# Rescheduling of the expert layer's tail: sparse-token dots and sums, the output turn, and the hand-over of weights and norm tiles to the next layer

A Trainium2 kernel in raw Bass, reviewed for correctness before it was run.

## The reference

~~~python
import math
import jax, jax.numpy as jnp
from jax import lax
import numpy as np
D_MODEL = 1024
BATCH = 1
SEQ = 256
DEPTH = 2
CHUNK = 64
Q_BLOCK = 128
HEAD_DIM = 64
EPS = 1e-6
ROPE_THETA = 500000.0
ROPE_DIMS = HEAD_DIM // 4
A_HEADS = 4
A_VDIM = 2 * HEAD_DIM
B_HEADS = 8
B_LEFT_CHUNKS = 8
B_BAND = (B_LEFT_CHUNKS + 1) * CHUNK
REL_CLIP = 128
C_HEADS = 8
BRANCH_WIDTH = 512
N_BRANCH = 3
PEER_HEADS = 8
N_KEYS = 128
N_EXPERTS = N_KEYS * N_KEYS
PEER_QDIM = 256
PEER_HALF = PEER_QDIM // 2
PEER_TOPK = 16
PEER_TOKEN_BLOCK = 128
A_QK_W = A_HEADS * 2 * HEAD_DIM
A_V_W = A_HEADS * A_VDIM
B_W = B_HEADS * HEAD_DIM
C_W = C_HEADS * HEAD_DIM
GATE_W = N_BRANCH * D_MODEL
SPLIT_SIZES = (A_QK_W, A_QK_W, A_V_W, B_W, B_W, B_W, C_W, C_W, C_W, GATE_W)
SPLIT_POINTS = tuple(int(v) for v in np.cumsum(SPLIT_SIZES)[:-1])
IN_COLS = sum(SPLIT_SIZES)
kernel_name = 'hybrid_diff_band_stickbreak_peer'
def rms_norm(x, g):
    xf = x.astype(jnp.float32)
    y = xf * lax.rsqrt(jnp.mean(xf * xf, axis=-1, keepdims=True) + EPS)
    return (y * g.astype(jnp.float32)).astype(x.dtype)
def rope_tables(seq):
    inv = 1.0 / (ROPE_THETA ** (jnp.arange(0, ROPE_DIMS, 2, dtype=jnp.float32) / ROPE_DIMS))
    ang = jnp.arange(seq, dtype=jnp.float32)[:, None] * inv[None, :]
    return jnp.cos(ang), jnp.sin(ang)
def apply_partial_rope(x, cos, sin):
    half = ROPE_DIMS // 2
    x1, x2, xp = x[..., :half], x[..., half:ROPE_DIMS], x[..., ROPE_DIMS:]
    c = cos.astype(x.dtype)
    s = sin.astype(x.dtype)
    return jnp.concatenate([x1 * c - x2 * s, x2 * c + x1 * s, xp], axis=-1)
def diff_attention(q, k, v, lam, subln_g, lam_init):
    B, H, _, S, d = q.shape
    nb = S // Q_BLOCK
    qb = jnp.moveaxis(q.reshape(B, H, 2, nb, Q_BLOCK, d), 3, 0)
    key_chunk = jnp.arange(S) // CHUNK
    scale = d ** -0.5
    def one_block(args):
        qblk, i = args
        s = jnp.einsum('bhcqd,bhckd->bhcqk', qblk, k).astype(jnp.float32) * scale
        q_chunk = (i * Q_BLOCK + jnp.arange(Q_BLOCK)) // CHUNK
        mask = key_chunk[None, :] <= q_chunk[:, None]
        s = jnp.where(mask, s, -jnp.inf)
        p = jax.nn.softmax(s, axis=-1)
        w = p[:, :, 0] - lam * p[:, :, 1]
        return jnp.einsum('bhqk,bhkv->bhqv', w.astype(v.dtype), v)
    o = lax.map(one_block, (qb, jnp.arange(nb)))
    o = jnp.moveaxis(o, 0, 2).reshape(B, H, S, v.shape[-1])
    return rms_norm(o, subln_g) * (1.0 - lam_init)
def chunk_band_attention(q, k, v, rel_bias):
    B, H, S, d = q.shape
    nc = S // CHUNK
    qc = q.reshape(B, H, nc, CHUNK, d)
    def band(t):
        tc = t.reshape(B, H, nc, CHUNK, d)
        tp = jnp.pad(tc, ((0, 0), (0, 0), (B_LEFT_CHUNKS, 0), (0, 0), (0, 0)))
        return jnp.concatenate([tp[:, :, j:j + nc] for j in range(B_LEFT_CHUNKS + 1)], axis=3)
    kb, vb = band(k), band(v)
    s = jnp.einsum('bhcqd,bhckd->bhcqk', qc, kb).astype(jnp.float32) * (d ** -0.5)
    qi = jnp.arange(CHUNK)[:, None]
    m = jnp.arange(B_BAND)[None, :]
    dist = qi + B_LEFT_CHUNKS * CHUNK - m
    rel_idx = jnp.clip(dist, -REL_CLIP, REL_CLIP) + REL_CLIP
    bias = rel_bias[:, rel_idx].astype(jnp.float32)
    valid = (jnp.arange(nc)[:, None] + (jnp.arange(B_BAND) // CHUNK)[None, :] - B_LEFT_CHUNKS) >= 0
    s = jnp.where(valid[None, None, :, None, :], s + bias[None, :, None], -jnp.inf)
    p = jax.nn.softmax(s, axis=-1)
    o = jnp.einsum('bhcqk,bhckd->bhcqd', p.astype(vb.dtype), vb)
    return o.reshape(B, H, S, d)
def stick_breaking_attention(q, k, v):
    B, H, S, d = q.shape
    nb = S // Q_BLOCK
    qb = jnp.moveaxis(q.reshape(B, H, nb, Q_BLOCK, d), 2, 0)
    key_pos = jnp.arange(S)
    scale = d ** -0.5
    def one_block(args):
        qblk, i = args
        z = jnp.einsum('bhqd,bhkd->bhqk', qblk, k).astype(jnp.float32) * scale
        q_pos = i * Q_BLOCK + jnp.arange(Q_BLOCK)
        strict = key_pos[None, :] < q_pos[:, None]
        log_keep = jnp.where(strict, jax.nn.log_sigmoid(-z), 0.0)
        later = lax.cumsum(log_keep, axis=3, reverse=True) - log_keep
        a = jnp.where(strict, jnp.exp(jax.nn.log_sigmoid(z) + later), 0.0)
        return jnp.einsum('bhqk,bhkd->bhqd', a.astype(v.dtype), v)
    o = lax.map(one_block, (qb, jnp.arange(nb)))
    return jnp.moveaxis(o, 0, 2).reshape(B, H, S, d)
def peer(xn, wq, subkeys, u, v):
    B, S, D = xn.shape
    T = B * S
    xt = xn.reshape(T, D)
    q = (xt @ wq).reshape(T, PEER_HEADS, 2, PEER_HALF)
    s = jnp.einsum('thpc,phnc->thpn', q, subkeys).astype(jnp.float32)
    top_s, top_i = lax.top_k(s, PEER_TOPK)
    cand_s = top_s[:, :, 0, :, None] + top_s[:, :, 1, None, :]
    cand_i = top_i[:, :, 0, :, None] * N_KEYS + top_i[:, :, 1, None, :]
    best_s, best_pos = lax.top_k(cand_s.reshape(T, PEER_HEADS, PEER_TOPK * PEER_TOPK), PEER_TOPK)
    expert = jnp.take_along_axis(cand_i.reshape(T, PEER_HEADS, PEER_TOPK * PEER_TOPK), best_pos, axis=-1)
    g = jax.nn.softmax(best_s, axis=-1)
    nb = T // PEER_TOKEN_BLOCK
    def one_block(args):
        xb, eb, gb = args
        ub = u[eb]
        hid = jax.nn.gelu(jnp.einsum('td,thkd->thk', xb, ub), approximate=False)
        vb = v[eb]
        return jnp.einsum('thk,thkd->td', (gb * hid).astype(vb.dtype), vb)
    out = lax.map(one_block, (xt.reshape(nb, PEER_TOKEN_BLOCK, D),
                              expert.reshape(nb, PEER_TOKEN_BLOCK, PEER_HEADS, PEER_TOPK),
                              g.reshape(nb, PEER_TOKEN_BLOCK, PEER_HEADS, PEER_TOPK)))
    return out.reshape(B, S, D)
def setup_inputs(seed: int = 0) -> dict:
    key = jax.random.key(seed)
    ks = jax.random.split(key, 20)
    nrm = lambda k, shape, sc: jax.random.normal(k, shape, jnp.float32) * sc
    gain = lambda k, shape: 1.0 + 0.02 * jax.random.normal(k, shape, jnp.float32)
    return {
        'x': nrm(ks[0], (BATCH, SEQ, D_MODEL), 1.0),
        'norm1_g': gain(ks[1], (DEPTH, D_MODEL)),
        'w_in': nrm(ks[2], (DEPTH, D_MODEL, IN_COLS), D_MODEL ** -0.5),
        'a_qnorm_g': gain(ks[3], (DEPTH, HEAD_DIM)),
        'a_knorm_g': gain(ks[4], (DEPTH, HEAD_DIM)),
        'lam_q1': nrm(ks[5], (DEPTH, HEAD_DIM), 0.1),
        'lam_k1': nrm(ks[6], (DEPTH, HEAD_DIM), 0.1),
        'lam_q2': nrm(ks[7], (DEPTH, HEAD_DIM), 0.1),
        'lam_k2': nrm(ks[8], (DEPTH, HEAD_DIM), 0.1),
        'a_subln_g': gain(ks[9], (DEPTH, A_VDIM)),
        'b_qnorm_g': gain(ks[10], (DEPTH, HEAD_DIM)),
        'b_knorm_g': gain(ks[11], (DEPTH, HEAD_DIM)),
        'b_rel_bias': nrm(ks[12], (DEPTH, B_HEADS, 2 * REL_CLIP + 1), 0.1),
        'w_branch': nrm(ks[13], (DEPTH, N_BRANCH, BRANCH_WIDTH, D_MODEL), BRANCH_WIDTH ** -0.5),
        'w_out': nrm(ks[14], (DEPTH, D_MODEL, D_MODEL), D_MODEL ** -0.5),
        'norm2_g': gain(ks[15], (DEPTH, D_MODEL)),
        'peer_wq': nrm(ks[16], (DEPTH, D_MODEL, PEER_HEADS * PEER_QDIM), D_MODEL ** -0.5),
        'peer_subkeys': nrm(ks[17], (DEPTH, 2, PEER_HEADS, N_KEYS, PEER_HALF), PEER_HALF ** -0.5),
        'peer_u': nrm(ks[18], (DEPTH, N_EXPERTS, D_MODEL), D_MODEL ** -0.5),
        'peer_v': nrm(ks[19], (DEPTH, N_EXPERTS, D_MODEL), PEER_HEADS ** -0.5),
    }
def reference(x, norm1_g, w_in, a_qnorm_g, a_knorm_g, lam_q1, lam_k1, lam_q2, lam_k2,
              a_subln_g, b_qnorm_g, b_knorm_g, b_rel_bias, w_branch, w_out, norm2_g,
              peer_wq, peer_subkeys, peer_u, peer_v):
    B, S, D = x.shape
    cos, sin = rope_tables(S)
    for layer in range(DEPTH):
        lam_init = 0.8 - 0.6 * math.exp(-0.3 * layer)
        h = rms_norm(x, norm1_g[layer])
        proj = h @ w_in[layer]
        (aq, ak, av, bq, bk, bv, cq, ck, cv, gl) = jnp.split(proj, SPLIT_POINTS, axis=-1)
        aq = jnp.transpose(aq.reshape(B, S, A_HEADS, 2, HEAD_DIM), (0, 2, 3, 1, 4))
        ak = jnp.transpose(ak.reshape(B, S, A_HEADS, 2, HEAD_DIM), (0, 2, 3, 1, 4))
        av = jnp.transpose(av.reshape(B, S, A_HEADS, A_VDIM), (0, 2, 1, 3))
        aq = apply_partial_rope(rms_norm(aq, a_qnorm_g[layer]), cos, sin)
        ak = apply_partial_rope(rms_norm(ak, a_knorm_g[layer]), cos, sin)
        lam = (jnp.exp(jnp.sum(lam_q1[layer].astype(jnp.float32) * lam_k1[layer].astype(jnp.float32)))
               - jnp.exp(jnp.sum(lam_q2[layer].astype(jnp.float32) * lam_k2[layer].astype(jnp.float32)))
               + lam_init)
        ya = diff_attention(aq, ak, av, lam, a_subln_g[layer], lam_init)
        ya = jnp.transpose(ya, (0, 2, 1, 3)).reshape(B, S, A_V_W)
        to_heads = lambda t, nh: jnp.transpose(t.reshape(B, S, nh, HEAD_DIM), (0, 2, 1, 3))
        bq = rms_norm(to_heads(bq, B_HEADS), b_qnorm_g[layer])
        bk = rms_norm(to_heads(bk, B_HEADS), b_knorm_g[layer])
        yb = chunk_band_attention(bq, bk, to_heads(bv, B_HEADS), b_rel_bias[layer])
        yb = jnp.transpose(yb, (0, 2, 1, 3)).reshape(B, S, B_W)
        yc = stick_breaking_attention(to_heads(cq, C_HEADS), to_heads(ck, C_HEADS), to_heads(cv, C_HEADS))
        yc = jnp.transpose(yc, (0, 2, 1, 3)).reshape(B, S, C_W)
        branches = jnp.stack([ya, yb, yc], axis=2)
        up = jnp.einsum('bsnw,nwd->bsnd', branches, w_branch[layer])
        gates = jax.nn.sigmoid(gl.reshape(B, S, N_BRANCH, D).astype(jnp.float32)).astype(up.dtype)
        merged = jnp.sum(gates * up, axis=2)
        x = x + merged @ w_out[layer]
        h2 = rms_norm(x, norm2_g[layer])
        x = x + peer(h2, peer_wq[layer], peer_subkeys[layer], peer_u[layer], peer_v[layer])
    return x
_drawn_inputs = setup_inputs
def setup_inputs(seed=0):
    import zlib
    import numpy as np
    out = dict(_drawn_inputs(seed))
    spreads = {}
    factors = {'b_qnorm_g': 4.161, 'b_knorm_g': 4.197}
    for name, (base, spread) in spreads.items():
        noise = np.random.default_rng([zlib.crc32(name.encode()), seed]).standard_normal(out[name].shape)
        drawn = base * np.exp(spread * noise) if base else spread * noise
        out[name] = __import__('jax').numpy.asarray(drawn.astype(out[name].dtype))
    for name, factor in factors.items():
        out[name] = (out[name] * factor).astype(out[name].dtype)
    return out
~~~

## The kernel before

This version passed the check below.

Parts that the change does not touch are left out, as marked.

~~~python
import math
from contextlib import ExitStack
import numpy as np
import concourse.bass as bass
from concourse import mybir
D, T, LAYERS = 1024, 256, 2
P = 128
TT = T // P
KC = D // P
HD = 64
A_HEADS, B_HEADS, C_HEADS = 4, 8, 8
PEER_HEADS, KEYS, TOPK = 8, 128, 16
REL = 128
SLOTS, SLOT = 4, 1024
N_QKV, N_GATE, N_BR, N_OUT, N_WQ = 36, 24, 12, 8, 16
N_STREAM = N_QKV + N_GATE + N_BR + N_OUT + N_WQ
PAIRS = KEYS // 2
EARLY = 24
FILL = PAIRS - EARLY
N_EARLY = 2 * EARLY
N_LAYER = N_STREAM + 4 * PAIRS
N_U = N_EARLY + 2 * FILL
N_POOL = N_U + SLOTS
N_DVE = N_LAYER - N_POOL
SPARSE = 32
DENSE = T - SPARSE
PARTS = P // SPARSE
GROUPS = DENSE // 4
RING = 4 * SPARSE // 32 - 1
GATHERS = 2 * SPARSE
STEPS = list(range(11, FILL - 1, 3))
STEPS += [FILL + 2 + i for i in range(SPARSE - len(STEPS))]
FIRST_SUM = STEPS[-1] + 3 - FILL
STEPS += [FILL + FIRST_SUM + i for i in range(SPARSE)]
DOUBLED = [(u * (GROUPS - FILL + 1)) // (FILL - 4) for u in range(FILL)]
def groups_of(pair):
    extra = min(DOUBLED[pair], GROUPS - FILL + 1)
    two = pair and extra > min(DOUBLED[pair - 1], GROUPS - FILL + 1)
    last = pair + extra
    return [(e, n) for e, n in (((0, last - 1), (1, last)) if two else ((1, last),)) if n < GROUPS]
PAIR_OF = {n: pair for pair in range(FILL) for _, n in groups_of(pair)}
BUILT = [4 * sum(1 for n in PAIR_OF if PAIR_OF[n] <= pair) for pair in range(FILL)]
ROUNDS = N_LAYER // SLOTS
N_USED = 27 + 18 + 6 + 6
UP_ORDER = (2, 0, 1)
BLOCKS = (6, 7, 0, 1, 3, 4, 8, 2, 5)
STEP_SLOTS = (2, 1) * 8
STEP_FROM = [sum(STEP_SLOTS[:i]) for i in range(17)]
EPS = 1e-6
SCALE = HD ** -0.5
NEG = -1e30
C_N1, C_N2, C_SUB, C_LAMI, C_OML, C_COS, C_SIN = 0, 8, 16, 17, 18, 19, 35
C_GAIN, C_LAM = 51, 307
C_HEAD = 563
N_PAR = 567
TOK, VV, QKT, GATE, YT, MRG, BIAS, SCR = 0, 6144, 9216, 15360, 21504, 24576, 26624, 28672
ROPE, LAMW, PAR, MASKS = MRG, MRG + 256, SCR + 3072, SCR + 3072 + 608
SRING, PTR, YSQ, YAN, UPT = 0, 1536, 2560, 3584, 4608
PQT, SSB, CAND, EQ, TOPV, TOPI, TOPF, BV, BEST_D = (
# ... lines 60 to 65 left out
class Count:
    def __init__(self):
        self.n = 0
    def one(self, ins):
        self.n += 1
def pool_v(pair, e):
    return N_U + 2 * pair + e
def dve_v(pair, e):
    return N_STREAM + 2 * (pair - 2) + e
def build(nc, x_in, stream, w_u, w_v, subk, params, bias_in, u_rows, gain_rows, out):
    F = mybir.dt.float32
    FR = mybir.dt.float32r
    U32 = mybir.dt.uint32
    BF = mybir.dt.bfloat16
    ALU = mybir.AluOpType
    ACT = mybir.ActivationFunctionType
    AX = mybir.AxisListType
    ctx = ExitStack()
    with ctx:
        def sb(name, shape, dt=F):
            return ctx.enter_context(nc.sbuf_tensor(name, shape, dt))
        def sem(name):
            return ctx.enter_context(nc.semaphore(name))
        def overlay(*tensors):
            with ExitStack() as region:
                return [region.enter_context(nc.sbuf_tensor(n, shape, dt)) for n, shape, dt in tensors]
# ... lines 92 to 123 left out
        ps = ctx.enter_context(nc.psum_tensor("ps", [P, 8, 512], F))
# ... lines 125 to 170 left out
        G = view(0, KEYS, DENSE)
# ... lines 172 to 207 left out
        outT_ready = Signal(sem("outT_ready"), 4)
        outT_mm = Signal(sem("outT_mm"), 4)
        xs_loaded = Signal(sem("xs_loaded"), 16 * PARTS)
        gain_loaded = Signal(sem("gain_loaded"), 16)
        rows_known = Signal(sem("rows_known"), 1)
        gathered = [Signal(sem(f"gathered{b}"), 16 * len(range(b, GATHERS, RING))) for b in range(RING)]
        g_taken = Signal(sem("g_taken"), GATHERS)
        hid_gelu = Signal(sem("hid_gelu"), 1)
        wgt_hi = Signal(sem("wgt_hi"), PAIRS - 2)
        diag_ready = Signal(sem("diag_ready"), 1)
        spread_mm = Signal(sem("spread_mm"), 1)
        spread_ready = Signal(sem("spread_ready"), 1)
        renormed = Signal(sem("renormed"), 4)
        squared = Signal(sem("squared"), 4)
        rstd_ready = Signal(sem("rstd_ready"), 4)
        normT_mm = Signal(sem("normT_mm"), 8)
        gained = Signal(sem("gained"), 8)
        hT_hi_ready = Signal(sem("hT_hi_ready"), 12)
        hT_ready = Signal(sem("hT_ready"), 12)
# ... lines 227 to 314 left out
        def score_bank(i):
            return 2 if i else 4
        def fill_key(pair):
            return KEYS - N_EARLY - 2 * (pair + 1)
        def block_end(i, second):
# ... lines 320 to 329 left out
        @block.sync
        def _(sp):
            def load_x(n):
                sp.dma_start(x_tile(n), x_in[:, n % 2, (n // 2) * 512:(n // 2 + 1) * 512]).then_inc(x_ready[n].sem, 16)
            def load(layer, n, slot, source, signal=w_ready):
                sp.wait_ge(signal.sem, signal.at(layer, n))
                sp.sem_inc(seen_sp, 1)
                sp.dma_start(raw[:, slot, :], source).then_inc(w_loaded[slot].sem, 16)
            for layer in range(LAYERS):
                def load_stream(r, k, first=False):
                    load(layer, r * SLOTS + (min(k - 1, 0) if first else k + 1 - SLOTS), k,
                         stream[bass.ds(r * SLOTS + (layer * N_STREAM + k), 1), :, :].rearrange("a p n -> p (a n)"))
                for k in range(SLOTS):
                    if layer == 0 and k < 2:
                        load_x(2 * k)
                        load_x(2 * k + 1)
                    if layer and k >= 2:
                        sp.wait_ge(early_ready.sem, early_ready.at(layer, 0))
                    load_stream(0, k, first=True)
                with sp.Fori(1, N_STREAM // SLOTS) as r:
                    for k in range(SLOTS):
                        load_stream(r, k)
                def load_u(j, n, slot, signal=w_ready):
                    load(layer, n, slot, w_u[bass.ds(j + layer * KEYS, 1), :, :].rearrange("a p n -> p (a n)"), signal)
                def load_v(j, n, slot, signal=w_ready):
                    load(layer, n, slot, w_v[bass.ds(layer, 1), :, bass.ds(j, 1), :].rearrange(
                        "a p b n -> p (a b n)"), signal)
                for i in range(SLOTS):
# ... lines 358 to 376 left out
            for n in range(4):
                sp.wait_ge(x_ready[n].sem, x_ready[n].at(LAYERS, 16))
                sp.dma_start(out[:, n % 2, (n // 2) * 512:(n // 2 + 1) * 512], x_tile(n)).then_inc(stored, 16)
            sp.wait_ge(stored, 64)
        @block.gpsimd
        def _(pool):
# ... lines 383 to 392 left out
            own.one(nc.gpsimd.iota(iota[:], pattern=[[1, P]], base=0, channel_multiplier=0,
                                     allow_small_or_imprecise_dtypes=True).then_inc(pool_chain, 1))
            pool.wait_ge(pool_chain, own.n)
            pool.sem_inc(constants, 1)
# ... lines 397 to 399 left out
            with pool.Fori(0, LAYERS) as layer:
# ... lines 401 to 403 left out
                def inverse_root(dst, src, count, wait_for, n, ready):
                    pool.wait_ge(wait_for.sem, wait_for.at(layer, n))
                    pool.sem_inc(seen_pool, 1)
                    own.one(nc.gpsimd.tensor_scalar(dst, src, 1.0 / count, EPS, ALU.mult, ALU.add).then_inc(pool_chain, 1))
                    pool.wait_ge(pool_chain, own.n)
                    nc.gpsimd.tensor_tensor(dst, dst, half_neg[:, 0:dst.shape[-1]], ALU.pow
# ... lines 410 to 421 left out
                nc.gpsimd.tensor_tensor(bias[:], bias[:],
                                        blockmask[:].unsqueeze(1).broadcast_to([P, B_HEADS, 2 * P]),
                                        ALU.add).then_inc(bias_ready.sem, 1)
                for i in range(8):
                    inverse_root(qk_rs[:, i, :], qk_ss[:, i, :], HD, ss_ready, i + 1, qkrs_ready)
# ... lines 427 to 430 left out
                def split_e(n, slot):
                    pool.wait_ge(hi_ready.sem, hi_ready.at(layer, N_STREAM + n + 1))
                    pool.sem_inc(seen_pool, 1)
                    nc.gpsimd.tensor_tensor(w_lo[:, slot, :], raw[:, slot, :], w_hi[:, slot, :].bitcast(F), ALU.subtract
                                            ).then_inc(early_ready.sem, 1)
                def gather(q):
                    table, s = (u_rows, q) if q < SPARSE else (w_v.rearrange("l p k n -> (l p k) n"), q - SPARSE)
                    if q >= RING:
                        pool.wait_ge(g_taken.sem, g_taken.at(layer, q - RING + 1))
                        pool.sem_inc(seen_pool, 1)
                    nc.gpsimd.indirect_dma_start(
                        out=ring[q % RING], out_offset=None, in_=table,
                        in_offset=bass.IndirectOffsetOnAxis(ap=row_of[:, s:s + 1], axis=0)
                        ).then_inc(gathered[q % RING].sem, 16)
                with pool.Fori(0, N_EARLY // SLOTS) as r:
                    for i in range(SLOTS):
                        pool.wait_ge(hi_ready.sem, hi_ready.at(layer, r * SLOTS + (N_STREAM + i + 1)))
                        pool.sem_inc(seen_pool, 1)
                        nc.gpsimd.tensor_tensor(w_lo[:, i, :], raw[:, i, :], w_hi[:, i, :].bitcast(F), ALU.subtract
                                                ).then_inc(early_ready.sem, 1)
                asked = RING
                for pair in range(FILL):
# ... lines 453 to 458 left out
                        for q in range(RING):
                            gather(q)
                    while pair > 4 and asked < GATHERS and STEPS[asked - RING] + 2 <= pair:
                        gather(asked)
                        asked += 1
                for pair in range(PAIRS):
                    if pair < 2:
                        for e in range(2):
                            split_e(N_U + 2 * pair + e, 2 * pair + e)
                    while asked < GATHERS and STEPS[asked - RING] + 2 <= FILL + pair:
                        gather(asked)
                        asked += 1
                pool.wait_ge(pool_chain, own.n)
                pool.sem_clear(pool_chain)
                own.n = 0
        @block.tensor
        def _(pe):
            mm = nc.tensor.matmul
            for s in (v_mm, g_mm):
                pe.sem_inc(s.sem, s.start)
            def product(out_, left, right, start, stop, group=False):
                mm(out_, left[0], right[0], start=start, stop=False, skip_group_check=group)
                mm(out_, left[0], right[1], start=False, stop=False, skip_group_check=group)
# ... lines 482 to 491 left out
            def transposes(dst, src, count):
                for q in range(count):
                    last = nc.tensor.transpose(dst[:, q * P:(q + 1) * P], src[:, q * P:(q + 1) * P], ident[:])
                return last
            def norm_transposes(done, tiles):
                for n in tiles:
                    done(n)
                    transposes(ps[:, n, :], x_tile(n), 4).then_inc(normT_mm.sem, 1)
            def x_there(n, layer=0):
                pe.wait_ge(x_ready[n].sem, x_ready[n].at(layer, 16))
            norm_transposes(x_there, (0, 1))
            for layer in range(LAYERS):
                def spread():
                    pe.wait_ge(masks_ready.sem, masks_ready.at(layer, 1))
                    pe.wait_ge(diag_ready.sem, diag_ready.at(layer, 1))
                    mm(ps[:, 0, 0:T], ones, diag[:].rearrange("p t q -> p (t q)"), start=True, stop=True
                       ).then_inc(spread_mm.sem, 1)
                def by_token(lhs, bank, n0, signal, first_wait, lhs_wait=lambda k, t: None, after=lambda k: None):
                    for k in range(4):
                        pe.wait_ge(w_ready.sem, w_ready.at(layer, n0 + k + 1))
# ... lines 512 to 516 left out
                                last = product(ps[:, bank(t), :],
                                               [a[:, 2 * k + kc, t * P:(t + 1) * P] for a in lhs],
                                               [w[:, (n0 + k) % SLOTS, kc * 512:(kc + 1) * 512] for w in (w_hi, w_lo)],
                                               start=(k == 0 and kc == 0), stop=(k == 3 and kc == 1))
                            if k == 3:
                                last.then_inc(signal.sem, 1)
                        if k < 3:
                            last.then_inc(w_used.sem, 1)
                        after(k)
                norm_transposes(lambda n: x_there(n, layer), (2,))
                def h_wait(k, t):
                    if k % 2 == 0:
                        pe.wait_ge(hT_ready.sem, hT_ready.at(layer, k + t + 1))
                def side_tile(n, ten, t):
                    bank = 4 + (n % 4 if n < 10 else n % 2)
                    if n >= 10:
                        pe.wait_ge(side_ev.sem, side_ev.at(layer, max(10, n - 1)))
                    transposes(ps[:, bank, :], tok[:, ten, t, :], 4).then_inc(side_mm.sem, 1)
                def c_transposes(ten):
# ... lines 536 to 603 left out
                }
                for cb in range(9):
                    def bank_free(t):
                        if cb >= 2:
                            pe.wait_ge(qkv_ev.sem, qkv_ev.at(layer, 2 * cb + t - 3))
                    def after_slot(k):
                        for work, which in between.get(4 * cb + k, ()):
                            work(which)
                        if 4 * cb + k == 0:
                            norm_transposes(lambda n: x_there(n, layer), (3,))
                    by_token((hT_hi, hT_lo), lambda t: 2 * (cb % 2) + t, 4 * cb, qkv_mm, bank_free,
                             h_wait if cb == 0 else lambda k, t: None, after_slot)
                def gate_slot(n):
                    cb, k = n // 4, n % 4
                    slot = N_QKV + n
                    if n == 0:
                        pe.wait_ge(yc_ready.sem, yc_ready.at(layer, 2))
                    pe.wait_ge(w_ready.sem, w_ready.at(layer, slot + 1))
                    for t in range(TT):
# ... lines 623 to 779 left out
                def fill_slot(u, k, e):
                    pe.wait_ge(early_ready.sem, early_ready.at(layer, u * 2 + (N_EARLY + e + 1)))
                    for kc in range(KC):
                        last = product(ps[:, 2 + k, e * DENSE:(e + 1) * DENSE],
# ... lines 784 to 787 left out
                def fill_pair(u, k, groups):
                    pe.wait_ge(fill_used.sem, fill_used.at(layer, u - 1))
                    for e in range(2):
                        fill_slot(u, k, e)
                        for at, n, hot_at in groups:
                            if at == e:
                                gate_group(n, hot_at)
                pe.wait_ge(early_gelu.sem, early_gelu.at(layer, EARLY - 1))
                fill_slot(0, 0, 0)
                fill_slot(0, 0, 1)
                gate_group(0, 0)
                pe.wait_ge(early_gelu.sem, early_gelu.at(layer, EARLY))
                pe.sem_inc(seen_pe, 1)
                for u in range(1, FILL):
                    fill_pair(u, u % 2, [(e, n, n % 2) for e, n in groups_of(u)])
                def expert_chunk(k, e, c, first=False):
                    dims = slice(c * P, (c + 1) * P)
                    mm(ps[:, c, 0:2 * DENSE], w_hi[:, 2 * k + e, dims], wgt[:, k, e, :, :].rearrange("p a b -> p (a b)"),
# ... lines 806 to 810 left out
                for e in range(2):
                    pe.wait_ge(early_ready.sem, early_ready.at(layer, pool_v(0, e) + 1))
                    for c in (0, 1, 4, 5, 6, 7):
                        expert_chunk(0, e, c, first=(e == 0))
                pe.wait_ge(fill_used.sem, fill_used.at(layer, FILL))
                pe.sem_inc(seen_pe, 1)
                for e in range(2):
# ... lines 818 to 831 left out
                expert_out(PAIRS - 2, 0, w_ready, dve_v(PAIRS - 2, 0))
                pe.wait_ge(wgt_ready.sem, wgt_ready.at(layer, PAIRS))
                pe.wait_ge(w_ready.sem, w_ready.at(layer, N_DVE))
                def out_transposes(n):
                    pe.wait_ge(outT_ready.sem, outT_ready.at(layer, n + 1))
                    for c in (2 * n, 2 * n + 1):
                        last = transposes(ps[:, c, :], outT[:, c, :], 2)
                    last.then_inc(outT_mm.sem, 1)
                for n in range(4):
                    for c in (2 * n, 2 * n + 1):
                        for e in range(2):
                            last = expert_chunk(1, e, c)
                    last.then_inc((v_part if n < 3 else v_mm).sem, 1)
                    if n == 2:
                        out_transposes(0)
                for n in range(1, 4):
                    out_transposes(n)
                    if n == 2 and layer + 1 < LAYERS:
                        x_there(1, layer + 1)
                        norm_transposes(lambda n: x_there(n, layer + 1), (0, 1))
        @block.scalar
        def _(act):
            f = nc.scalar.activation
            own = Count()
            for s in (hi_ready, early_gelu):
                act.sem_inc(s.sem, s.start)
            act.dma_start(gains[:], params[:, :, 0:16].rearrange("l p n -> p l n")).then_inc(gains_loaded, 16)
            act.wait_ge(constants, 1)
            with act.Fori(0, LAYERS) as layer:
                def load_small():
                    act.wait_ge(wgt_ready.sem, wgt_ready.at(layer, 0))
                    act.wait_ge(g_taken.sem, g_taken.at(layer, 0))
                    act.dma_start(par[:], params[bass.ds(layer, 1), :, :].rearrange("a p n -> p (a n)")
                                  ).then_inc(par_loaded.sem, 16)
                def load_bias():
                    act.dma_start(bias[:].rearrange("p a b -> p (a b)"),
                                  bias_in[bass.ds(layer, 1), :, :].rearrange("a p n -> p (a n)")
                                  ).then_inc(bias_loaded.sem, 16)
                def split(n):
                    if n < SLOTS:
                        act.wait_ge(v_mm.sem, v_mm.at(layer, n // 2 - 1))
                    else:
                        sig, count = used(n - SLOTS)
                        act.wait_ge(sig.sem, sig.at(layer, count))
                    w = w_loaded[n % SLOTS]
                    act.wait_ge(w.sem, w.at(layer, 16 * (n // SLOTS + 1)))
                    f(w_hi[:, n % SLOTS, :], raw[:, n % SLOTS, :], ACT.Copy).then_inc(hi_ready.sem, 1)
                def square_sums(done):
                    for t in range(TT):
# ... lines 881 to 884 left out
                    f(h_tile(hT_hi, n), htmp[:, n, :].rearrange("p (a b) -> p a b", a=4), ACT.Copy
                      ).then_inc(hT_hi_ready.sem, 1)
                def round_tiles(which, tiles):
                    for n in tiles:
                        act.wait_ge(gained.sem, gained.at(layer, 4 * which + n + 1))
                        round_h(n)
                def take_spread():
                    act.wait_ge(spread_mm.sem, spread_mm.at(layer, 1))
                    f(rstd_b[:], ps[:, 0, 0:T], ACT.Copy).then_inc(spread_ready.sem, 1)
                split(0)
                round_tiles(0, (0, 1))
                split(1)
                load_small()
                split(2)
                round_tiles(0, (2, 3))
                split(3)
                def rows_ready(t):
                    for n in (t, t + 2):
                        act.wait_ge(x_ready[n].sem, x_ready[n].at(layer, 16))
# ... lines 904 to 909 left out
                def take_block(cb):
                    block = BLOCKS[cb]
                    for t in range(TT):
# ... lines 913 to 916 left out
                        if block in normed:
                            f(sq[:, 2 * normed[block] + t, :], ps[:, bank, :], ACT.Square, scale=rstd[:, t:t + 1]
                              ).then_inc(sq_ready.sem, 1)
                        f(where[block][:, t, :], ps[:, bank, :], ACT.Copy, scale=rstd[:, t:t + 1]).then_inc(qkv_ev.sem, 1)
                def take_side_tile(n, ten, t):
                    act.wait_ge(side_mm.sem, side_mm.at(layer, n + 1))
                    bank = 4 + (n % 4 if n < 10 else n % 2)
                    gain = par[:, C_HEAD + ten:C_HEAD + ten + 1] if ten < 4 else 1.0
                    f(qkT[:, ten, :, t * P:(t + 1) * P], ps[:, bank, :].rearrange("p (a b) -> p a b", a=4),
                      ACT.Copy, scale=gain).then_inc(side_ev.sem, 1)
                def take_c_transposes(ten):
                    for t in range(TT):
# ... lines 929 to 940 left out
                def take_c_scores(c):
                    act.wait_ge(side_mm.sem, side_mm.at(layer, 4 + c + 1))
                    own.one(f(ce[:, c, :], ps[:, 4 + c % 4, :], ACT.Abs, scale=SCALE).then_inc(act_chain, 1))
                    c_abs[c] = own.n
                    f(cz[:, c, :], ps[:, 4 + c % 4, :], ACT.Copy, scale=SCALE).then_inc(side_ev.sem, 1)
                c_exp = {}
                def c_exponents(i):
# ... lines 948 to 955 left out
                def round_keep(i):
# ... lines 957 to 959 left out
                    act.wait_ge(keep_ready.sem, keep_ready.at(layer, i + 1))
                    f(keep_hi[:, 3 * i:3 * i + 3, :], ce[:, 3 * i:3 * i + 3, :], ACT.Copy).then_inc(keep_rounded.sem, 1)
                def c_weights(c):
                    act.wait_ge(loga_ready.sem, loga_ready.at(layer, c + 1))
                    f(cz[:, c, :], cz[:, c, :], ACT.Exp).then_inc(a_exp.sem, 1)
                def take_c_out(o):
                    act.wait_ge(cout_mm.sem, cout_mm.at(layer, o + 1))
                    f(yT[:, 2, 2 * o:2 * o + 2, :], ps[:, 6 + o, :].rearrange("p (a b) -> p a b", a=2),
                      ACT.Copy).then_inc(yc_ready.sem, 1)
                between = {
                    6: ((take_c_transposes, 4),), 9: ((take_c_transposes, 5),),
# ... lines 971 to 1091 left out
                def take_route(t):
                    act.wait_ge(rtT_mm.sem, rtT_mm.at(layer, t + 1))
                    dense = slice(SPARSE if t == 0 else 0, P)
                    f(route[:, :, t * P + dense.start:(t + 1) * P],
                      route_ps(t)[:, 0:2 * P].rearrange("p (a b) -> p a b", a=2)[:, :, dense], ACT.Copy)
                    f(route_hi[:, t * P:(t + 1) * P], route_ps(t)[:, 2 * P:3 * P], ACT.Copy).then_inc(route_ready.sem, 1)
                for t in range(TT):
                    take_route(t)
                act.wait_ge(early_mm.sem, early_mm.at(layer, EARLY))
                f(G[:, KEYS - 2:KEYS, :], ps[:, 3, 0:2 * DENSE].rearrange("p (a b) -> p a b", a=2), ACT.Gelu
                  ).then_inc(early_gelu.sem, 1)
# ... lines 1103 to 1114 left out
                def copy_low(n):
                    act.wait_ge(g_mm.sem, g_mm.at(layer, n + 1))
                    if n:
                        act.wait_ge(g_ready.sem, g_ready.at(layer, n))
                    f(low[:], g_parts[n % 2][:, :, 1, :], ACT.Copy).then_inc(low_copied.sem, 1)
                def take_hidden(u):
                    act.wait_ge(fill_mm.sem, fill_mm.at(layer, 2 * u + 2))
# ... lines 1122 to 1127 left out
                for u in range(FILL):
                    for e in range(2):
# ... lines 1130 to 1136 left out
                        fill_split(2 * u + e + 4, fill_mm, 2 * u + e + 1)
                def round_weights(it, k, at):
                    act.wait_ge(v_mm.sem, v_mm.at(layer, it * 2 + (k - 1)))
                    act.sem_inc(seen_act, 1)
                    f(wgt[:, k, :, 0, :], G[:, bass.ds(it * 4 + at, 2), :], ACT.Copy).then_inc(wgt_hi.sem, 1)
                    for e in range(2):
                        split_e(2 * k + e, it + (N_STREAM + N_U) // SLOTS, v_mm, it * 2 + (k - 1))
                with act.Fori(1, EARLY // 2) as it:
                    for k in range(2):
                        round_weights(it, k, KEYS - N_EARLY + 2 * k)
                act.wait_ge(g_taken.sem, g_taken.at(layer, SPARSE))
                act.sem_inc(seen_act, 1)
                f(hid, hid, ACT.Gelu, scale=scale_of).then_inc(hid_gelu.sem, 1)
                with act.Fori(EARLY // 2, PAIRS // 2) as it:
                    for k in range(2):
                        round_weights(it, k, 2 * k - 2 * EARLY)
                for n in range(4):
                    done, count = (v_part, n + 1) if n < 3 else (v_mm, PAIRS)
                    act.wait_ge(done.sem, done.at(layer, count))
                    act.sem_inc(seen_act, 1)
                    f(v_low[:, 2 * n:2 * n + 2, :], ps[:, 2 * n:2 * n + 2, DENSE:2 * DENSE], ACT.Copy
                      ).then_inc(v_lows.sem, 1)
                act.wait_ge(act_chain, own.n)
                act.sem_clear(act_chain)
                own.n = 0
        @block.vector
        def _(dve):
            v = nc.vector
            own = Count()
            for s in (wgt_ready, w_ready, fill_used, kept_done):
                dve.sem_inc(s.sem, s.start)
            dve.wait_ge(constants, 1)
            dve.wait_ge(gains_loaded, 16)
            dve.sem_inc(seen_dve, 1)
            for layer in range(LAYERS):
                def split(n, layer=layer):
                    for i in n:
                        dve.wait_ge(hi_ready.sem, hi_ready.at(layer, i + 1))
                        v.tensor_tensor(w_lo[:, i % SLOTS, :], raw[:, i % SLOTS, :],
                                        w_hi[:, i % SLOTS, :].bitcast(F), ALU.subtract).then_inc(w_ready.sem, 1)
                def gain_tiles(which, tiles, layer=layer):
                    for n in tiles:
                        dve.wait_ge(normT_mm.sem, normT_mm.at(layer, 4 * which + n + 1))
                        at = (C_N1, C_N2)[which] + 4 * (n // 2)
                        gain = gains[:, layer, at:at + 4]
                        v.tensor_tensor(htmp[:, n, :].rearrange("p (a b) -> p a b", a=4),
                                        ps[:, n, :].rearrange("p (a b) -> p a b", a=4),
                                        gain.unsqueeze(2).broadcast_to([P, 4, P]), ALU.mult).then_inc(gained.sem, 1)
                def rest_tiles(at, tiles, layer=layer):
                    for n in tiles:
                        dve.wait_ge(hT_hi_ready.sem, hT_hi_ready.at(layer, at + n + 1))
# ... lines 1188 to 1216 left out
                dve.wait_ge(dve_chain, own.n)
                v.tensor_reduce(lam[:, 0:2], lam_w[:], AX.X, ALU.add).then_inc(lam_sum.sem, 1)
                dve.wait_ge(lam_exp.sem, lam_exp.at(layer, 1))
                own.one(v.tensor_tensor(lam[:, 4:5], lam[:, 2:3], lam[:, 3:4], ALU.subtract).then_inc(dve_chain, 1))
                dve.wait_ge(dve_chain, own.n)
                own.one(v.tensor_scalar(lam[:, 5:6], lam[:, 4:5], par[:, C_LAMI:C_LAMI + 1], -1.0,
                                        ALU.add, ALU.mult).then_inc(dve_chain, 1))
                def head_sums(i):
                    dve.wait_ge(sq_ready.sem, sq_ready.at(layer, i + 1))
# ... lines 1226 to 1573 left out
                def add_kept(n):
                    dve.wait_ge(low_copied.sem, low_copied.at(layer, n + 1))
                    top = fill_key(PAIR_OF[n] - 1)
                    high = g_parts[n % 2][:, :, 0, top:KEYS]
                    own.one(v.tensor_tensor(high, high, low[:, :, top:KEYS], ALU.add).then_inc(dve_chain, 1))
                    made[-1] = own.n
                def add_late(n):
                    top = fill_key(PAIR_OF[n] - 1)
                    v.tensor_tensor(G[:, 0:top, 4 * n:4 * n + 4],
                                    g_parts[n % 2][:, :, 0, :].rearrange("p t j -> p j t")[:, 0:top, :],
                                    low[:].rearrange("p t j -> p j t")[:, 0:top, :], ALU.add).then_inc(g_ready.sem, 1)
                def keep(n):
                    dve.wait_ge(dve_chain, made[-1])
# ... lines 1587 to 1609 left out
                dve.wait_ge(dve_chain, own.n)
                dve.wait_ge(early_gelu.sem, early_gelu.at(layer, EARLY))
                def weigh(p):
                    k = p % 2
# ... lines 1614 to 1622 left out
                def landed(q):
                    signal = gathered[q % RING]
                    dve.wait_ge(signal.sem, signal.at(layer, 16 * (q // RING + 1)))
                def dot(s):
                    landed(s)
                    rows_ = ring[s % RING]
                    v.scalar_tensor_tensor(out=rows_, in0=rows_, scalar=1.0, in1=xs, op0=ALU.mult, op1=ALU.mult,
                                           accum_out=hid[:, s:s + 1]).then_inc(g_taken.sem, 1)
                def share_out():
                    dve.wait_ge(hid_gelu.sem, hid_gelu.at(layer, 1))
                    own.one(v.tensor_tensor(hid, hid, share, ALU.mult).then_inc(dve_chain, 1))
                    dve.wait_ge(dve_chain, own.n)
                def add_rows(s):
                    q = SPARSE + s
                    landed(q)
                    rows_ = ring[q % RING]
                    if s == 0:
                        last = v.tensor_scalar(xs, rows_, hid[:, 0:1], None, ALU.mult)
                    else:
                        dve.wait_ge(g_taken.sem, g_taken.at(layer, q))
                        last = v.scalar_tensor_tensor(out=xs, in0=rows_, scalar=hid[:, s:s + 1], in1=xs,
                                                      op0=ALU.mult, op1=ALU.add)
                    last.then_inc(g_taken.sem, 1)
                def add_sparse():
                    dve.wait_ge(g_taken.sem, g_taken.at(layer, GATHERS))
                    dve.sem_inc(seen_dve, 1)
                    own.one(v.tensor_tensor(x[0:SPARSE, 0, :], x[0:SPARSE, 0, :], xs[0:SPARSE, :], ALU.add).then_inc(dve_chain, 1))
                    for j in range(1, PARTS):
                        own.one(v.tensor_copy(ring[j - 1][0:SPARSE, :], xs[j * SPARSE:(j + 1) * SPARSE, :]).then_inc(dve_chain, 1))
                    for j in range(1, PARTS):
                        dve.wait_ge(dve_chain, own.n)
                        own.one(v.tensor_tensor(x[0:SPARSE, 0, :], x[0:SPARSE, 0, :], ring[j - 1][0:SPARSE, :], ALU.add
                                                ).then_inc(dve_chain, 1))
                    dve.wait_ge(dve_chain, own.n)
                for u in range(FILL):
                    for _, n in groups_of(u):
                        add_kept(n)
                        add_late(n)
                        if n + 2 < GROUPS:
                            make_hot(n + 2)
                        keep(n)
                        if n + 2 < GROUPS:
                            make_rest(n + 2)
# ... lines 1666 to 1671 left out
                    if u in STEPS:
                        dot(STEPS.index(u))
                dve.wait_ge(fill_used.sem, fill_used.at(layer, FILL))
                dve.sem_inc(seen_dve, 1)
                for p in range(2, PAIRS):
                    weigh(p)
                    for e in range(2):
                        split_e(2 * p + e, 2 * (p % 2) + e)
                    if p == FIRST_SUM:
                        share_out()
                    if FILL + p in STEPS:
                        q = STEPS.index(FILL + p)
                        if q < SPARSE:
                            dot(q)
                        else:
                            add_rows(q - SPARSE)
                    if FILL + p == STEPS[-1] + 1:
                        add_sparse()
                dve.wait_ge(v_part.sem, v_part.at(layer, 1))
                dve.sem_inc(seen_dve, 1)
                own.one(v.memset(outT[:, :, 0:SPARSE], 0.0).then_inc(dve_chain, 1))
                dve.wait_ge(dve_chain, own.n)
                def turn(n):
                    dve.wait_ge(v_lows.sem, v_lows.at(layer, n + 1))
                    v.tensor_tensor(outT[:, 2 * n:2 * n + 2, SPARSE:T], ps[:, 2 * n:2 * n + 2, 0:DENSE],
                                    v_low[:, 2 * n:2 * n + 2, :], ALU.add).then_inc(outT_ready.sem, 1)
                def add_experts(half):
                    dve.wait_ge(outT_mm.sem, outT_mm.at(layer, 2 * half + 2))
                    dve.sem_inc(seen_dve, 1)
                    for t in range(TT):
                        tile = x_tile(2 * half + t).rearrange("p (a b) -> p a b", a=4)
                        v.tensor_tensor(tile, tile, ps[:, 4 * half:4 * half + 4, t * P:(t + 1) * P], ALU.add
                                        ).then_inc(x_ready[2 * half + t].sem, 16)
                turn(0)
                turn(1)
                turn(2)
                add_experts(0)
                turn(3)
                if layer + 1 < LAYERS:
                    gain_tiles(0, (0,), layer + 1)
                add_experts(1)
                if layer + 1 < LAYERS:
                    gain_tiles(0, (1,), layer + 1)
                    split((0,), layer + 1)
                    rest_tiles(0, (0, 1), layer + 1)
                dve.wait_ge(dve_chain, own.n)
                dve.sem_clear(dve_chain)
                own.n = 0
def kernel(x, norm1_g, w_in, a_qnorm_g, a_knorm_g, lam_q1, lam_k1, lam_q2, lam_k2, a_subln_g, b_qnorm_g,
           b_knorm_g, b_rel_bias, w_branch, w_out, norm2_g, peer_wq, peer_subkeys, peer_u, peer_v):
    import concourse.bacc as bacc
    from concourse.bass_utils import run_bass_kernel_spmd
    L = LAYERS
    f32 = np.float32
# ... lines 1726 to 1773 left out
    args = [nc.dram_tensor(k, a.shape, mybir.dt.from_np(a.dtype), kind="ExternalInput").ap()
            for k, a in arrays.items()]
    out = nc.dram_tensor("out_0", (P, TT, D), mybir.dt.float32, kind="ExternalOutput").ap()
# ... lines 1777 to 1780 left out
~~~

## The change

The change shortens the serial stretch between the two layers. The dots over gathered rows are spread over an explicit list of fill pairs. The four partial sums of the sparse tokens are folded in one per pair, with ScalarE moving them across partitions while VectorE adds. The first stream slots of the next layer load as soon as each raw slot is free. Their first split, the norm transposes and the first two normalised tiles run before the second half of the experts' output is added. ScalarE's layer loop is unrolled so that it can reach into the next layer.

~~~diff
--- before.py
+++ after.py
@@ -27,12 +27,14 @@
 PARTS = P // SPARSE
 GROUPS = DENSE // 4
 RING = 4 * SPARSE // 32 - 1
 GATHERS = 2 * SPARSE
-STEPS = list(range(11, FILL - 1, 3))
+FILL_DOTS = (8, 12, 16, 19, 23, 27, 31, 35, 37, 38)
+STEPS = list(FILL_DOTS)
 STEPS += [FILL + 2 + i for i in range(SPARSE - len(STEPS))]
 FIRST_SUM = STEPS[-1] + 3 - FILL
 STEPS += [FILL + FIRST_SUM + i for i in range(SPARSE)]
+LAST_SUM = STEPS[-1] - FILL
 DOUBLED = [(u * (GROUPS - FILL + 1)) // (FILL - 4) for u in range(FILL)]
 def groups_of(pair):
     extra = min(DOUBLED[pair], GROUPS - FILL + 1)
     two = pair and extra > min(DOUBLED[pair - 1], GROUPS - FILL + 1)
@@ -213,8 +215,9 @@
         gathered = [Signal(sem(f"gathered{b}"), 16 * len(range(b, GATHERS, RING))) for b in range(RING)]
         g_taken = Signal(sem("g_taken"), GATHERS)
         hid_gelu = Signal(sem("hid_gelu"), 1)
         wgt_hi = Signal(sem("wgt_hi"), PAIRS - 2)
+        sums_moved = Signal(sem("sums_moved"), PARTS - 1)
         diag_ready = Signal(sem("diag_ready"), 1)
         spread_mm = Signal(sem("spread_mm"), 1)
         spread_ready = Signal(sem("spread_ready"), 1)
         renormed = Signal(sem("renormed"), 4)
@@ -335,18 +338,16 @@
                 sp.wait_ge(signal.sem, signal.at(layer, n))
                 sp.sem_inc(seen_sp, 1)
                 sp.dma_start(raw[:, slot, :], source).then_inc(w_loaded[slot].sem, 16)
             for layer in range(LAYERS):
-                def load_stream(r, k, first=False):
-                    load(layer, r * SLOTS + (min(k - 1, 0) if first else k + 1 - SLOTS), k,
+                def load_stream(r, k):
+                    load(layer, r * SLOTS + (k + 1 - SLOTS), k,
                          stream[bass.ds(r * SLOTS + (layer * N_STREAM + k), 1), :, :].rearrange("a p n -> p (a n)"))
                 for k in range(SLOTS):
                     if layer == 0 and k < 2:
                         load_x(2 * k)
                         load_x(2 * k + 1)
-                    if layer and k >= 2:
-                        sp.wait_ge(early_ready.sem, early_ready.at(layer, 0))
-                    load_stream(0, k, first=True)
+                    load_stream(0, k)
                 with sp.Fori(1, N_STREAM // SLOTS) as r:
                     for k in range(SLOTS):
                         load_stream(r, k)
                 def load_u(j, n, slot, signal=w_ready):
@@ -464,9 +465,9 @@
                 for pair in range(PAIRS):
                     if pair < 2:
                         for e in range(2):
                             split_e(N_U + 2 * pair + e, 2 * pair + e)
-                    while asked < GATHERS and STEPS[asked - RING] + 2 <= FILL + pair:
+                    while pair and asked < GATHERS and STEPS[asked - RING] + 2 <= FILL + pair:
                         gather(asked)
                         asked += 1
                 pool.wait_ge(pool_chain, own.n)
                 pool.sem_clear(pool_chain)
@@ -522,9 +523,10 @@
                                 last.then_inc(signal.sem, 1)
                         if k < 3:
                             last.then_inc(w_used.sem, 1)
                         after(k)
-                norm_transposes(lambda n: x_there(n, layer), (2,))
+                if layer == 0:
+                    norm_transposes(lambda n: x_there(n, layer), (2,))
                 def h_wait(k, t):
                     if k % 2 == 0:
                         pe.wait_ge(hT_ready.sem, hT_ready.at(layer, k + t + 1))
                 def side_tile(n, ten, t):
@@ -609,9 +611,9 @@
                     def after_slot(k):
                         for work, which in between.get(4 * cb + k, ()):
                             work(which)
                         if 4 * cb + k == 0:
-                            norm_transposes(lambda n: x_there(n, layer), (3,))
+                            norm_transposes(lambda n: x_there(n, layer), (3,) if layer == 0 else (2, 3))
                     by_token((hT_hi, hT_lo), lambda t: 2 * (cb % 2) + t, 4 * cb, qkv_mm, bank_free,
                              h_wait if cb == 0 else lambda k, t: None, after_slot)
                 def gate_slot(n):
                     cb, k = n // 4, n % 4
@@ -843,22 +845,23 @@
                             last = expert_chunk(1, e, c)
                     last.then_inc((v_part if n < 3 else v_mm).sem, 1)
                     if n == 2:
                         out_transposes(0)
-                for n in range(1, 4):
+                        out_transposes(1)
+                if layer + 1 < LAYERS:
+                    x_there(1, layer + 1)
+                    norm_transposes(lambda n: x_there(n, layer + 1), (0, 1))
+                for n in range(2, 4):
                     out_transposes(n)
-                    if n == 2 and layer + 1 < LAYERS:
-                        x_there(1, layer + 1)
-                        norm_transposes(lambda n: x_there(n, layer + 1), (0, 1))
         @block.scalar
         def _(act):
             f = nc.scalar.activation
             own = Count()
             for s in (hi_ready, early_gelu):
                 act.sem_inc(s.sem, s.start)
             act.dma_start(gains[:], params[:, :, 0:16].rearrange("l p n -> p l n")).then_inc(gains_loaded, 16)
             act.wait_ge(constants, 1)
-            with act.Fori(0, LAYERS) as layer:
+            for layer in range(LAYERS):
                 def load_small():
                     act.wait_ge(wgt_ready.sem, wgt_ready.at(layer, 0))
                     act.wait_ge(g_taken.sem, g_taken.at(layer, 0))
                     act.dma_start(par[:], params[bass.ds(layer, 1), :, :].rearrange("a p n -> p (a n)")
@@ -866,9 +869,9 @@
                 def load_bias():
                     act.dma_start(bias[:].rearrange("p a b -> p (a b)"),
                                   bias_in[bass.ds(layer, 1), :, :].rearrange("a p n -> p (a n)")
                                   ).then_inc(bias_loaded.sem, 16)
-                def split(n):
+                def split(n, layer=layer):
                     if n < SLOTS:
                         act.wait_ge(v_mm.sem, v_mm.at(layer, n // 2 - 1))
                     else:
                         sig, count = used(n - SLOTS)
@@ -890,9 +893,10 @@
                         round_h(n)
                 def take_spread():
                     act.wait_ge(spread_mm.sem, spread_mm.at(layer, 1))
                     f(rstd_b[:], ps[:, 0, 0:T], ACT.Copy).then_inc(spread_ready.sem, 1)
-                split(0)
+                if layer == 0:
+                    split(0)
                 round_tiles(0, (0, 1))
                 split(1)
                 load_small()
                 split(2)
@@ -1146,17 +1150,28 @@
                         round_weights(it, k, KEYS - N_EARLY + 2 * k)
                 act.wait_ge(g_taken.sem, g_taken.at(layer, SPARSE))
                 act.sem_inc(seen_act, 1)
                 f(hid, hid, ACT.Gelu, scale=scale_of).then_inc(hid_gelu.sem, 1)
-                with act.Fori(EARLY // 2, PAIRS // 2) as it:
+                def gather_sums(j):
+                    f(ring[j - 1][0:SPARSE, :], xs[j * SPARSE:(j + 1) * SPARSE, :], ACT.Copy).then_inc(sums_moved.sem, 1)
+                with act.Fori(EARLY // 2, LAST_SUM // 2) as it:
                     for k in range(2):
                         round_weights(it, k, 2 * k - 2 * EARLY)
+                for p in range(LAST_SUM // 2 * 2, PAIRS):
+                    round_weights(p // 2, p % 2, 2 * (p % 2) - 2 * EARLY)
+                    if p == LAST_SUM + 1:
+                        act.wait_ge(g_taken.sem, g_taken.at(layer, GATHERS))
+                        act.sem_inc(seen_act, 1)
+                    if 1 <= p - LAST_SUM < PARTS:
+                        gather_sums(p - LAST_SUM)
                 for n in range(4):
                     done, count = (v_part, n + 1) if n < 3 else (v_mm, PAIRS)
                     act.wait_ge(done.sem, done.at(layer, count))
                     act.sem_inc(seen_act, 1)
                     f(v_low[:, 2 * n:2 * n + 2, :], ps[:, 2 * n:2 * n + 2, DENSE:2 * DENSE], ACT.Copy
                       ).then_inc(v_lows.sem, 1)
+                    if n == 1 and layer + 1 < LAYERS:
+                        split(0, layer + 1)
                 act.wait_ge(act_chain, own.n)
                 act.sem_clear(act_chain)
                 own.n = 0
         @block.vector
@@ -1642,19 +1657,18 @@
                         dve.wait_ge(g_taken.sem, g_taken.at(layer, q))
                         last = v.scalar_tensor_tensor(out=xs, in0=rows_, scalar=hid[:, s:s + 1], in1=xs,
                                                       op0=ALU.mult, op1=ALU.add)
                     last.then_inc(g_taken.sem, 1)
-                def add_sparse():
-                    dve.wait_ge(g_taken.sem, g_taken.at(layer, GATHERS))
-                    dve.sem_inc(seen_dve, 1)
-                    own.one(v.tensor_tensor(x[0:SPARSE, 0, :], x[0:SPARSE, 0, :], xs[0:SPARSE, :], ALU.add).then_inc(dve_chain, 1))
-                    for j in range(1, PARTS):
-                        own.one(v.tensor_copy(ring[j - 1][0:SPARSE, :], xs[j * SPARSE:(j + 1) * SPARSE, :]).then_inc(dve_chain, 1))
-                    for j in range(1, PARTS):
+                def add_sums(j):
+                    part = xs[0:SPARSE, :]
+                    if j == 0:
+                        dve.wait_ge(g_taken.sem, g_taken.at(layer, GATHERS))
+                        dve.sem_inc(seen_dve, 1)
+                    else:
+                        dve.wait_ge(sums_moved.sem, sums_moved.at(layer, j))
                         dve.wait_ge(dve_chain, own.n)
-                        own.one(v.tensor_tensor(x[0:SPARSE, 0, :], x[0:SPARSE, 0, :], ring[j - 1][0:SPARSE, :], ALU.add
-                                                ).then_inc(dve_chain, 1))
-                    dve.wait_ge(dve_chain, own.n)
+                        part = ring[j - 1][0:SPARSE, :]
+                    own.one(v.tensor_tensor(x[0:SPARSE, 0, :], x[0:SPARSE, 0, :], part, ALU.add).then_inc(dve_chain, 1))
                 for u in range(FILL):
                     for _, n in groups_of(u):
                         add_kept(n)
                         add_late(n)
@@ -1684,10 +1698,10 @@
                         if q < SPARSE:
                             dot(q)
                         else:
                             add_rows(q - SPARSE)
-                    if FILL + p == STEPS[-1] + 1:
-                        add_sparse()
+                    if 1 <= p - LAST_SUM <= PARTS:
+                        add_sums(p - LAST_SUM - 1)
                 dve.wait_ge(v_part.sem, v_part.at(layer, 1))
                 dve.sem_inc(seen_dve, 1)
                 own.one(v.memset(outT[:, :, 0:SPARSE], 0.0).then_inc(dve_chain, 1))
                 dve.wait_ge(dve_chain, own.n)
@@ -1703,18 +1717,16 @@
                         v.tensor_tensor(tile, tile, ps[:, 4 * half:4 * half + 4, t * P:(t + 1) * P], ALU.add
                                         ).then_inc(x_ready[2 * half + t].sem, 16)
                 turn(0)
                 turn(1)
+                add_experts(0)
                 turn(2)
-                add_experts(0)
                 turn(3)
                 if layer + 1 < LAYERS:
-                    gain_tiles(0, (0,), layer + 1)
+                    split((0,), layer + 1)
+                    gain_tiles(0, (0, 1), layer + 1)
+                    rest_tiles(0, (0, 1), layer + 1)
                 add_experts(1)
-                if layer + 1 < LAYERS:
-                    gain_tiles(0, (1,), layer + 1)
-                    split((0,), layer + 1)
-                    rest_tiles(0, (0, 1), layer + 1)
                 dve.wait_ge(dve_chain, own.n)
                 dve.sem_clear(dve_chain)
                 own.n = 0
 def kernel(x, norm1_g, w_in, a_qnorm_g, a_knorm_g, lam_q1, lam_k1, lam_q2, lam_k2, a_subln_g, b_qnorm_g,
~~~

## The check

The check is the build for the chip, then a run in the instruction-level simulator with its race detector on. The run must end, and the outputs must be finite and agree with the reference within bounds. The ways it can end:

A. it passes
B. a data race: two accesses to the same memory (SBUF, PSUM or DRAM) that nothing orders, a PSUM bank conflict among them
C. a semaphore race: a wait that different increments can meet, or an increment or clear that is not ordered with a wait and can change what the wait sees
D. deadlock or hang: instructions wait on each other for ever, whether the build finds the cycle, the simulator stops, or the run times out
E. NaN or inf turns up in an output or on the way
F. wrong values: finite, but they differ from the reference by more than the check allows
G. a read of memory that was never written or still holds another tile's data, or an access out of bounds
H. the build refuses the kernel: no space, an operand or instruction that the hardware rules do not allow, or a check of the builder such as low-precision accumulation
I. the chip stops the program with an error

## The review, before the run

**Constants.** `FILL_DOTS` has 10 entries, as the old range had. `STEPS` is therefore 10 entries, then 42..63, then 66..97. `FIRST_SUM` stays 26 and `LAST_SUM` is 57. `add_sums` runs at p = 58..61 and `gather_sums` at p = 58..60, all below 64.

**wgt_hi.** Pairs 2..23 come from the first loop (22), 24..55 from `Fori(12, 28)` (32), and 56..63 from the unrolled tail (8). The total is 62 = `PAIRS - 2`. At p = 56 the G index is 28*4 - 48 = 64 = 2p - 48, as before.

**Ring and xs.** The last add raises `g_taken` to 64, and ScalarE waits for that before its first `gather_sums`. The last fills of ring 0, 1 and 2 are q = 63, 61 and 62, all consumed by then. VectorE waits `sums_moved.at(layer, j)`, and each later add also waits `dve_chain`.

In the next layer `load_small` waits for all of `wgt_ready`, which follows `add_sums(3)` in VectorE order. The first three gathers of the next layer wait for nothing in `gather` itself. The hidden code around them presumably waits on `rows_known`, which would come after those reads. The wait after the `outT` memset covers x before `add_experts`.

**Gathers.** The gather of row q is issued two steps after dot q - 3. For example, gather 3 is at pair 10 and its dot is at 19. Gather 11 is at 39 for p = 3. Gather 12 moves to pair 1 and is needed at p = 4. No cycle appears.

**Raw slots.** `load_stream(0, k)` waits `w_ready` at -3, -2, -1, 0. With 220 per layer that is 217..220, exactly the splits of pair 62 (slots 0, 1) and pair 63 (slots 2, 3). The dropped `early_ready` wait concerned Pool splits of pairs 0 and 1, whose slots have since been reloaded.

In layer 0 the value is `start - 3`, where the old code needed only `start - 1`. `start` is not visible. A start below 3 would give a negative wait.

**Early split.** `split(0, layer + 1)` waits `v_mm` at -1, which is 63: pair 62, the last reader of `w_hi` and `w_lo` slot 0, is done. It also waits for its load. VectorE's `w_lo` write follows through `hi_ready`.

**PSUM.** `out_transposes(0)` and `(1)` write banks 0–3 after `outT_ready` 1 and 2, while the last expert chunks use banks 6 and 7. `add_experts(0)` reads banks 0–3. PE waits `x_there(1, layer + 1)`, the second of the two reads, before it transposes into banks 0 and 1. Tiles 2 and 3 go to banks 2 and 3 while block 0 accumulates in 0 and 1. Slot 0 of that block waits `hT_ready`, which follows the gain reads. The same-bank collision rule of the Trainium skill's "PSUM — Partial Sum Buffer" is respected.

**Deadlock.** `add_experts(0)` needs `outT_mm` 2, and both transposes precede PE's n = 3 chunks. `turn(2)` needs ScalarE's third copy, which sits behind the early split, which needs only pair 62 and an SP load. `rest_tiles` needs ScalarE's next-layer rounding, which needs only `gained`. There is no cycle.

**Unrolled layer.** `split` binds `layer` by default argument. The other closures are called in their own iteration. `act_chain` is cleared at each end.

**Least trust.** Rounding tile 1, `rest_tiles` and `load_small` used to follow `add_experts(1)`, hence all reads of `outT`. They can now run during `out_transposes(2)` and `(3)`. If `outT` lies under `hT` or `htmp` in the same layout, tiles 0 and 1 cover chunks 0–3, which are already read. An overlap of `par` with chunks 4–7 would race, but `load_small` names its hazards explicitly and `outT` is not among them.

Next is the dot at u = 8 instead of 11. It needs xs loaded and scaled by then, in code not shown.

**Numerics.** The additions are the same and in the same order. The Copy is fp32 to fp32.

A 0.69, B 0.12, C 0.02, D 0.05, E 0.01, F 0.03, G 0.03, H 0.04, I 0.01.

Forecast: A.

## The result

The version passed the check. It also gave the right result on a Trainium2 chip.

## Which parts matter

Each of these was run through the same check:

- the change without its part at lines 894 to 1159 (from `split(0)`) of the kernel before: deadlocked ("DeadlockException: Deadlock detected! / simulate(): machine quiescent with 5 timeline(s) still parked — deadlock: /   core 0 I-1098: parked on SemWait { wait: SyncWait { sync_type: semaphore, id: 121, ant_name: Some("x_ready0"), wait_mode: sem_ge_reg, wait_value: None, wait_reg: Some("Pool_tmp_1093") }, receive_overhead_ns: 8 }")
- the change without its part at lines 1646 to 1716 (from `def add_sparse():`) of the kernel before: failed with a data race ("RaceCondition: Single-core race (core 0) / WRITE(arena) without proper synchronization with prior op WRITE(arena) which is Activation instruction #966, but this WRITE is only synchronized with Activation instructions through #965. / Prior Instruction I-13155 : ACT Activation out=[dt.float32@arena_set+28672:[[32768, 32], [1, 1024]]] in=[dt.float32@arena_set+1079296:[[32768, 32], [1, 1024]], 0, 1, 0] func=ActivationFunctionType.Copy  update:S[sums_moved]++1")

## Why

The runs with a part left out both bear on the new hand-over of the sparse sums, though each part also holds other edits of its engine (the early split on ScalarE, the order of the turns on VectorE). The other places rest on the code and on the passing run.

**Sums, count and order.** `LAST_SUM` is 57. `gather_sums(j)` runs on ScalarE at p = 57 + j for j = 1, 2, 3. `add_sums(j)` runs on VectorE at p = 58 + j, one pair later. That gives three increments of `sums_moved`, which matches `PARTS - 1`. The wait `sums_moved.at(layer, j)` comes before each read of `ring[j - 1]` in `add_sums`. In the other direction, ScalarE waits `g_taken.at(layer, GATHERS)` before its first move, so every ring buffer has been consumed and `xs` is final.

**What the first run shows.** Without the ScalarE part, nothing printed raises `sums_moved`. In VectorE's order `add_sums(1)` at p = 59 comes before `turn(0)` and both `add_experts`, so VectorE stops there. The printed parked wait is on `x_ready0` with a Pool register. It fits a follower: `add_experts(0)`, which raises that semaphore, stands after the stop. The message lists no other wait, so naming `sums_moved` as the root is read from the code.

**What the second run shows.** Without the VectorE part, the old `add_sparse` runs at p = 58 and copies into `ring[j - 1]` with no wait on `sums_moved`. ScalarE still moves the same parts. The prior write in the message updates `sums_moved`, and its input offset is 1079296 = 32 × 32768 + 30720. That is 32 partitions on, so it is `gather_sums(1)`. The second writer is not printed, but the old copy fits. So in that run nothing ordered VectorE's write at p = 58 behind ScalarE's move.

**No cycle in the new wait.** ScalarE's `round_weights` for pair p waits for p - 1 finished pairs, the last being pair p - 2. `add_sums(3)` at p = 61 needs ScalarE's p = 60, which needs pair 58 finished. VectorE gave that pair its weights three trips earlier.

**Same-engine x.** Each later add waits `dve_chain`. The wait after the `outT` memset covers the last one before `add_experts(0)` writes `x`. The Trainium skill's "VectorE: DVE Perf Modes" says program order alone does not make such a read safe.

**Slot reuse.** `load_stream(0, k)` waits `w_ready` at k - 3. With `N_DVE` = 220 these are 217 to 220, the splits of pairs 62 and 63 into slots 0 to 3, each the last reader of its own raw slot. A wait one lower would let slot k load under its reader (not run). The early `split(0, layer + 1)` waits `v_mm` at -1, which is 63 finished pairs. PE then still reads only slots 2 and 3.

**PSUM.** `out_transposes(0)` and `(1)` use banks 0–3, while the last chunks use banks 6 and 7. PE waits `x_there(1, layer + 1)`, hence both reads by `add_experts(0)`, before new transposes enter banks 0 and 1. Without a wait on `x_ready`, PE could write banks that VectorE is still reading (not run).

**Not settled.** No run isolates the new `FILL_DOTS`, the earlier loads, the reordered turns, or rounding and `load_small` running beside `out_transposes(2)` and `(3)`. Where `outT`, `hT_hi` and `par` lie relative to one another is not printed. The pass says only that no conflict was found there.

## On a chip

This version did give the right result on a Trainium2 chip, which the printed result states. A simulator pass alone leaves real timing open: by the Trainium skill's "PSUM — Partial Sum Buffer", two engines in one bank and quadrant at once raise an error and mostly leave wrong data, and the order here rests on waits in the code such as those on `outT_ready`, `outT_mm` and `x_ready`. How much time the new order saves is not shown.

## The review in hindsight

The forecast was right. The step that decided it was the pair of counts on `sums_moved` and `g_taken`: ScalarE moves only after 64 rows are taken, and VectorE waits `sums_moved.at(layer, j)` before each read. Each part run leaves out one side of that hand-over, together with other edits of that engine, and fails.

One real gap: the deadlock paragraph covers `add_experts(0)`, `turn(2)` and `rest_tiles`, but not the new wait inside the pair loop, where VectorE stops for ScalarE at p = 59 to 61 while ScalarE's rounding waits on PE. The only deadlock among the runs came with the part that feeds that wait left out. The printed `round_weights` wait would have closed its PE side in one line, since at p = 60 it needs finished pairs only up to pair 58.

The place given least trust, `outT` against the earlier `load_small` and `hT` writes, is tested by no part run. It passed as part of the whole. The reading of `load_stream(0, k)` as 217 to 220 holds on the printed constants, and the concern about `start` below 3 did not come true in the run.

## What to carry to other kernels

When part of a serial chain moves from one engine to another, treat the producer side and the consumer side as one change: the runs show a deadlock with the mover left out and a race with the waiter left out. Count the increments of the new semaphore against its waits, then check that the producer's own waits reach back to work the consumer has already done. In a deadlock report, follow the parked wait back through code order to a semaphore that nothing raises or to a cycle of waits, because the printed wait may be only a follower.
